# A change to a kernel

A Trainium2 kernel in Tile. Each change is traced through the code before it is run; then its result is given, and at the end why.

## The inputs

From the reference program:

~~~python
D_MODEL = 1024
BATCH = 1
SEQ = 2048
DEPTH = 2
GRID_W = 64
CTX_LEN = 256
N_MIXERS = 2
RMS_EPS = 1e-6
RW_HEAD = 64
RW_WIDTH = D_MODEL
RW_HEADS = RW_WIDTH // RW_HEAD
W_LORA = 64
A_LORA = 64
RW_IN_COLS = 4 * RW_WIDTH + 2 * (W_LORA + A_LORA)
RW_MIX_COLS = 3 * RW_WIDTH + 2 * (W_LORA + A_LORA)
GN_EPS = 64e-5
DA_HEADS = 8
DA_HEAD = 64
DA_VHEAD = 2 * DA_HEAD
DA_QW = DA_HEADS * 2 * DA_HEAD
DA_VW = DA_HEADS * DA_VHEAD
DA_GW = DA_VW
DA_IN_COLS = 2 * DA_QW + DA_VW + DA_GW
SUBLN_EPS = 1e-5
ROPE_THETA = 10000.0
ROPE_FREQS = DA_HEAD // 4
Q_BLOCK = 128
N_A = (DEPTH + 1) // 2
N_B = DEPTH // 2
kernel_name = "hybrid_rwkv7_diffattn_prefix_flow_block"
_drawn_inputs = setup_inputs
def setup_inputs(seed: int = 0) -> dict:
    key = jax.random.key(seed)
    ks = jax.random.split(key, 26)
    f32 = jnp.float32
    nrm = lambda k, shape, s: jax.random.normal(k, shape, f32) * s
    D = D_MODEL
    return {
        "x": nrm(ks[0], (BATCH, SEQ, D), 1.0),
        "c": nrm(ks[1], (BATCH, D), 1.0),
        "ctx": nrm(ks[2], (BATCH, CTX_LEN, D), 1.0),
        "c_ctx": nrm(ks[3], (D,), 1.0),
        "ada_w": nrm(ks[4], (DEPTH, D, 3 * D), 0.5 * D ** -0.5),
        "ada_b": nrm(ks[5], (DEPTH, 3 * D), 0.02),
        "norm_g": 1.0 + nrm(ks[6], (DEPTH, D), 0.02),
        "rw_in": nrm(ks[7], (N_A, D, RW_IN_COLS), D ** -0.5),
        "rw_mu": jax.random.uniform(ks[8], (N_A, RW_MIX_COLS), f32),
        "rw_w0": jax.random.uniform(ks[9], (N_A, 2, RW_WIDTH), f32, minval=-6.0, maxval=-1.0),
        "rw_w2": nrm(ks[10], (N_A, 2, W_LORA, RW_WIDTH), 0.1 * W_LORA ** -0.5),
        "rw_a0": nrm(ks[11], (N_A, 2, RW_WIDTH), 0.1),
        "rw_a2": nrm(ks[12], (N_A, 2, A_LORA, RW_WIDTH), 0.1 * A_LORA ** -0.5),
        "rw_kk": 0.85 + nrm(ks[13], (N_A, RW_WIDTH), 0.05),
        "rw_ka": 1.0 + nrm(ks[14], (N_A, RW_WIDTH), 0.05),
        "rw_rk": nrm(ks[15], (N_A, RW_HEADS, RW_HEAD), 0.1),
        "rw_gn_g": 1.0 + nrm(ks[16], (N_A, RW_WIDTH), 0.02),
        "rw_gn_b": nrm(ks[17], (N_A, RW_WIDTH), 0.02),
        "rw_out": nrm(ks[18], (N_A, RW_WIDTH, D), RW_WIDTH ** -0.5),
        "da_in": nrm(ks[19], (N_B, D, DA_IN_COLS), D ** -0.5),
        "da_qn": 1.0 + nrm(ks[20], (N_B, DA_HEAD), 0.02),
        "da_kn": 1.0 + nrm(ks[21], (N_B, DA_HEAD), 0.02),
        "da_lam": nrm(ks[22], (N_B, 4, DA_HEAD), 0.1),
        "da_subln": 1.0 + nrm(ks[23], (N_B, DA_VHEAD), 0.02),
        "da_out": nrm(ks[24], (N_B, DA_VW, D), DA_VW ** -0.5),
    }
def setup_inputs(seed=0):
    import zlib
    import numpy as np
    out = dict(_drawn_inputs(seed))
    spreads = {}
    factors = {'norm_g': 6.375,
     'rw_w2': 63.92,
     'rw_a0': 7.344,
     'rw_a2': 7.547,
     'rw_gn_g': 64.0,
     'rw_gn_b': 64.0,
     'da_qn': 56.609,
     'da_kn': 64.0,
     'da_lam': 8.0,
     'da_subln': 64.0,
     'rw_kk': 8.0}
    for name, (base, spread) in spreads.items():
        noise = np.random.default_rng([zlib.crc32(name.encode()), seed]).standard_normal(out[name].shape)
        drawn = base * np.exp(spread * noise) if base else spread * noise
        out[name] = jnp.asarray(drawn.astype(out[name].dtype))
    for name, factor in factors.items():
        out[name] = (out[name] * factor).astype(out[name].dtype)
    return out
~~~

## The kernel

This version passes the check below. Parts that the changes do not touch are left out, as marked.

~~~python
import itertools
import math
from contextlib import ExitStack, contextmanager
import numpy as np
import concourse.bass as bass
import concourse.tile as tile
from concourse import mybir
from concourse.masks import make_identity
F32 = mybir.dt.float32
F32R = mybir.dt.float32r
I32 = mybir.dt.int32
AF = mybir.ActivationFunctionType
ALU = mybir.AluOpType
AX = mybir.AxisListType
PSUM = bass.MemoryType.PSUM
DRAM = bass.MemoryType.DRAM
D = 1024
NCTX = 256
NLAT = 2048
T = NCTX + NLAT
KT = 8
CH = 64
NCH = T // CH
NPAIR = 8
HALF_DECAY = 0.5 * math.exp(-0.5)
LAM_INIT = 0.8 - 0.6 * math.exp(-0.3)
RSQRT_SEED = float(0x5F3759DF)
def bcast(ap, dim, n):
    ap = ap.unsqueeze(dim)
    shape = list(ap.shape)
    shape[dim] = n
    return ap.broadcast_to(shape)
# ... lines 33 to 35 left out
def in_order(k, *engines):
# ... lines 37 to 40 left out
    for ins in k.nc.cur_bb.bb.instructions[start:]:
        if ins.engine in engines:
            if ins.engine in last:
                k.tc.add_manual_dep(
# ... lines 45 to 48 left out
def rsqrt_steps(k, pool, s, n, tag, out=None, spread=None):
    nc = k.nc
    p = s.shape[0]
    y = pool.tile([p, n], F32, name=f"{tag}_y")
    t = pool.tile([p, n], F32, name=f"{tag}_t")
    nc.vector.tensor_scalar(y.bitcast(I32), s.bitcast(I32), -0.5, RSQRT_SEED, op0=ALU.mult, op1=ALU.add)
    for it in range(3):
        nc.vector.tensor_tensor(t, y, y, op=ALU.mult)
        nc.vector.scalar_tensor_tensor(t, t, -0.5, s, op0=ALU.mult, op1=ALU.mult)
        if it == 2 and out is not None:
            nc.vector.scalar_tensor_tensor(
                out, bcast(t, 2, spread), 1.5, bcast(y, 2, spread), op0=ALU.add, op1=ALU.mult)
            y = out
        else:
            nc.vector.scalar_tensor_tensor(y, t, 1.5, y, op0=ALU.add, op1=ALU.mult)
        yield y
def rsqrt(*args, **kwargs):
    for y in rsqrt_steps(*args, **kwargs):
        pass
    return y
def split_evac(k, dst_h, dst_l, ps):
    k.nc.scalar.copy(dst_h, ps)
    k.nc.vector.tensor_tensor(dst_l, ps, dst_h.bitcast(F32), op=ALU.subtract)
VEC_A = [("ada_b", 0, 24), ("ada_b", 1, 24), ("norm_g", 0, 8), ("norm_g", 1, 8), ("rw_mu", 0, 26),
         ("rw_w0", 0, 16), ("rw_a0", 0, 16)]
VEC_B = [("rw_kk", 0, 8), ("rw_ka", 0, 8), ("rw_rk", 0, 8), ("rw_gn_g", 0, 8), ("rw_gn_b", 0, 8),
         ("c", 0, 8), ("c_ctx", None, 8), ("da_subln", 0, 1)]
def setup(k, st):
    nc, tc, I = k.nc, k.tc, k.I
    con = st.enter_context(tc.tile_pool(name="con", bufs=1))
    k.con = con
    ident = con.tile([128, 128], F32, name="ident")
    make_identity(nc, ident)
    k.ident = ident
    with tc.tile_pool(name="p0", bufs=1) as p0, tc.tile_pool(name="p0w", bufs=3) as p0w, \
            tc.tile_pool(name="p0ps", bufs=2, space=PSUM) as pps:
        vecs = []
        for tag, lst in (("va", VEC_A), ("vb", VEC_B)):
            rows = p0.tile([128, 128], F32, name=f"rows_{tag}")
# ... lines 88 to 97 left out
            ps = pps.tile([128, 512], F32, name="ps")
            nc.tensor.transpose(ps[:, :128], rows, ident)
            v = con.tile([128, 128], F32, name=tag)
# ... lines 101 to 106 left out
        cv = con.tile([128, KT, 2], F32, name="cv")
        k.cv = cv
        th = p0.tile([128, KT], F32, name="th")
# ... lines 110 to 113 left out
    k.mod = [con.tile([128, 24, 2], F32, name=f"mod{layer}") for layer in range(2)]
# ... lines 115 to 133 left out
    cs = slice(4 * lo, 4 * hi)
# ... lines 135 to 140 left out
def gate_rows(k, layer, which, pool, psum, name):
    nc = k.nc
    ones = pool.tile([128, 128], F32, name="ones")
    nc.vector.memset(ones, 1.0)
    out = pool.tile([128, D], F32, name=name)
    for half in range(2):
        ps = psum()
        for j in range(4):
            dg = pool.tile([128, 128], F32, name="dg", bufs=2)
# ... lines 150 to 154 left out
def norm_rows(k, pool, x, junk):
    nc = k.nc
    ss = pool.tile([128, 1], F32, name="nm_ss")
    nc.scalar.activation(junk.rearrange("p a b -> p (a b)"), x, AF.Square, accum_out=ss)
    nc.vector.tensor_scalar(ss, ss, 1.0 / D, 1e-6, op0=ALU.mult, op1=ALU.add)
    rs = rsqrt(k, pool, ss, 1, "nm")
    nc.vector.tensor_scalar(x, x, rs, None, op0=ALU.mult)
# ... lines 162 to 177 left out
GROUPS = (
# ... lines 179 to 181 left out
)
def src_rows(k, t0, n):
    if t0 < NCTX:
        return k.I["ctx"][0, t0:t0 + n, :]
    return k.I["x"][0, t0 - NCTX:t0 - NCTX + n, :]
def phase1(k):
    nc, tc, I, S = k.nc, k.tc, k.I, k.S
    vec = k.vec
    with ExitStack() as st:
        pool = lambda name, bufs, **kw: st.enter_context(tc.tile_pool(name=name, bufs=bufs, **kw))
# ... lines 192 to 198 left out
        def cvec(name, like):
            return c1.tile([128, like.shape[1]], F32, name=name)
        def derived(name, src, a, b):
            t = cvec(name, src)
            nc.vector.tensor_scalar(t, src, a, b, op0=ALU.mult, op1=ALU.add)
            return t
# ... lines 205 to 214 left out
        bd = c1.tile([128, 128], F32, name="bd")
# ... lines 216 to 218 left out
        bd2 = c1.tile([128, 2], F32, name="bd2")
# ... lines 220 to 222 left out
        smask = c1.tile([128, 13, 64], F32, name="smask")
# ... lines 224 to 227 left out
        for d in range(2):
            e = c1.tile([128, 12, 65], F32, name=f"E1_{d}")
            nc.vector.memset(e[:, :, 0:1] if d == 0 else e[:, :, 64:65], 1.0)
            E1s.append(e)
        bank = lambda pool, name: lambda: pool.tile([128, 512], F32, name=name)
        mmb, msb, uqb = bank(mm, "mmps"), bank(ms, "msps"), bank(uq, "uqps")
        v3 = lambda t: t.rearrange("p (a b) -> p a b", b=64)
        def prepare(i, pool, share):
            x = pool.tile([128, D], F32, name="x")
            nc.sync.dma_start(out=x, in_=src_rows(k, 128 * i, 128))
            h = pool.tile([128, KT, 128], F32, name="ht")
            norm_rows(k, pool, x, h)
            yield
            flip_mod(k, 0, 1 if 128 * i < NCTX else 0, mmb, x, h, share)
            if 128 * i + 127 >= GROUPS[1][1][0][1]:
                nc.sync.dma_start(out=S["ht"][:, :, 128 * i:128 * i + 128], in_=h)
            yield h
        hH = hp.tile([128, KT, 772], F32R, name="hH")
        hL = hp.tile([128, KT, 772], F32R, name="hL")
        with tc.tile_pool(name="p1a", bufs=3) as wa, tc.tile_pool(name="p1f", bufs=7) as xf:
            first = [prepare(i, xf, 4) for i in range(7)]
            acc = [uqb()]
            for j, _ in enumerate(modulation(k, 0, 0, 4, 4, lambda: wa.tile([128, 2048], F32, name="ada"), acc,
                                             lambda: wa.tile([2, 512], F32, name="modrow"), msb)):
# ... lines 252 to 263 left out
        sp = pool("p1s", 1)
        def load_group(g):
            ew, loads, zeros, segs = GROUPS[g]
            for kt in range(KT):
                raw = (xp.tile([128, D], F32, name="x") if kt % 2 == 0 else
                       xp.tile([128, KT, 128], F32, name="ht").rearrange("p a b -> p (a b)"))
                for c in zeros:
                    nc.gpsimd.memset(raw[:, c:c + 1], 0.0)
                for c, t, n in loads:
                    nc.sync.dma_start(out=raw[:, c:c + n], in_=S["ht"][:, kt, t:t + n])
                split_evac(k, hH[:, kt, :ew], hL[:, kt, :ew], raw[:, :ew])
# ... lines 275 to 277 left out
        def weights():
            for col in columns:
                wr = wp.tile([128, KT, 128], F32, name="wr", bufs=1)
                nc.sync.dma_start(out=wr, in_=I["rw_in"][0][:, col:col + 128].rearrange("(a p) c -> p a c", p=128))
                wH = wp.tile([128, KT, 128], F32R, name="wH")
                wL = wp.tile([128, KT, 128], F32R, name="wL")
                split_evac(k, wH, wL, wr)
                ready.append((col, wH, wL))
                return
        def project(col):
            at, wH, wL = ready.pop()
            assert at == col
            weights()
            acc = [mmb() for _ in blocks]
            for kt in range(KT):
                for wt, ht, last in ((wH, hH, False), (wH, hL, False), (wL, hH, True)):
                    for a, (b0, b1) in zip(acc, blocks):
                        nc.tensor.matmul(a[:, :b1 - b0], wt[:, kt, :], ht[:, kt, b0:b1],
                                         start=(kt == 0 and wt is wH and ht is hH), stop=(kt == KT - 1 and last))
            return acc
        def shifted(acc, mi, name, bufs=None):
            U = up.tile([128, 772], F32, name="U")
            for a, (b0, b1) in zip(acc, blocks):
                nc.scalar.copy(U[:, b0:b1], a[:, :b1 - b0])
            m = up.tile([128, 768], F32, name=name, bufs=bufs)
# ... lines 303 to 311 left out
        def streams(d, g, p, pc, thw, tha, kk, km, rm, uks):
# ... lines 313 to 320 left out
            E2 = up.tile([128, 12, 64], F32, name="E2", bufs=1)
            nc.scalar.activation(E2, c3, AF.Exp, scale=-1.0)
            nc.vector.tensor_copy(k.dec[:, d, 12 * g:12 * g + 12, p], E1[:, :, 64] if d == 0 else E1[:, :, 0])
            QR = up.tile([128, 12, 2, 64], F32, name="QR")
            BK = up.tile([128, 12, 2, 64], F32, name="BK")
            nc.vector.tensor_tensor(QR[:, :, d, :], v3(kk), excl, op=ALU.mult)
            nc.vector.tensor_tensor(QR[:, :, 1 - d, :], v3(rm), incl, op=ALU.mult)
            uk = up.tile([128, 768], F32, name="uk")
# ... lines 329 to 339 left out
        def lora_weights(p):
            cs = slice(p * 128, (p + 1) * 128)
            w2 = wp.tile([128, 4, 128], F32, name="w2r", bufs=1)
            for j, (nm, d) in enumerate((("rw_w2", 0), ("rw_w2", 1), ("rw_a2", 0), ("rw_a2", 1))):
                for half in range(2):
                    nc.sync.dma_start(out=w2[half * 64:half * 64 + 64, j, :], in_=I[nm][0, d, :, cs])
            w2H = wp.tile([128, 4, 128], F32R, name="w2H", bufs=1)
            w2L = wp.tile([128, 4, 128], F32R, name="w2L", bufs=1)
            split_evac(k, w2H, w2L, w2)
            w2s.append((w2H, w2L))
        pending = iter(())
        for g in range(len(GROUPS)):
# ... lines 352 to 361 left out
            for j, nm in enumerate(("w", "a")):
# ... lines 363 to 368 left out
                for d in range(2):
                    s = sp.tile([128, 768], F32R, name=f"st_{nm}{d}")
# ... lines 371 to 374 left out
            def lora_out(d, j, w2H, w2L, p):
                nm, bias = (("w", hw0), ("a", ha0))[j]
                dst = up.tile([128, 768], F32, name=f"th{nm}", bufs=2)
                for b in range(2):
                    ps = uqb()
                    bs = slice(384 * b, 384 * b + 384)
                    for h, wt in enumerate((w2H, w2L)):
                        nc.tensor.matmul(ps[:, :384], wt[:, 2 * j + d, :], lora[(nm, d)][:, bs],
                                         start=(h == 0), stop=(h == 1))
                    nc.scalar.activation(dst[:, bs], ps[:, :384], AF.Tanh, scale=0.5,
                                         bias=bias[:, d * 8 + p:d * 8 + p + 1])
                return dst
            for p in range(NPAIR):
# ... lines 388 to 391 left out
                sq = up.tile([128, 768], F32, name="kt", bufs=1)
# ... lines 393 to 404 left out
                ss = up.tile([128, 12], F32, name="ss")
                nc.vector.tensor_scalar(ss, ps[:, :12], 1e-12, None, op0=ALU.add)
                rsb = up.tile([128, 12, 64], F32, name="kt", bufs=1)
# ... lines 408 to 411 left out
                kk = up.tile([128, 768], F32, name="kk", bufs=1)
# ... lines 413 to 424 left out
                sg = up.tile([128, 772], F32, name="sg", bufs=1)
# ... lines 426 to 429 left out
                if p % 2 == 0:
                    vtok = up.tile([128, 6, 2, 2, 64], F32, name="vtok", bufs=1)
# ... lines 432 to 448 left out
                streams(1, g, p, pc, thw[1], tha[1], kk, km, rm, uks)
                def bonus(p, pc, uks, rm, vm, sg, gs, segs):
                    nc.vector.tensor_tensor(uks[0], uks[0], uks[1], op=ALU.add)
                    nc.vector.scalar_tensor_tensor(uks[0], rm, rkv[:, pc], uks[0], op0=ALU.mult, op1=ALU.mult)
# ... lines 453 to 472 left out
ORDER = (list(range(NCH)), list(range(NCTX // CH - 1, -1, -1)) + list(range(NCH - 1, NCTX // CH - 1, -1)))
def causal_masks(k, pool):
    nc = k.nc
    mk = pool.tile([128, 2, 2, 64], F32, name="causal")
# ... lines 477 to 486 left out
def phase2(k):
    nc, tc, S = k.nc, k.tc, k.S
    ident = k.ident
    LO, HI = slice(0, 64), slice(64, 128)
    LEAD = 9
    with ExitStack() as st:
        pool = lambda name, bufs, **kw: st.enter_context(tc.tile_pool(name=name, bufs=bufs, **kw))
# ... lines 494 to 502 left out
        Xs = [c2.tile([128, 16, 64], F32, name=f"X{d}") for d in range(2)]
        U = c2.tile([128, 32, 64], F32, name="U")
        Tt = c2.tile([128, 32, 32], F32, name="Tt")
        Dg = c2.tile([128, 32, 32], F32, name="Dg")
# ... lines 507 to 511 left out
        ring = lambda name, n: [c2.tile(wide, F32, name=f"{name}{i}") for i in range(n)]
        LAs, LBs, BAs, BBs = ring("LA", LEAD + 1), ring("LB", LEAD + 1), ring("BA", 2), ring("BB", 2)
        def load(s):
            d, n = s % 2, ORDER[s % 2][s // 2]
            LA, LB = LAs[s % (LEAD + 1)], LBs[s % (LEAD + 1)]
            BA, BB = BAs[s % 2], BBs[s % 2]
            for t, nm, rows in ((BA, "bk", LO), (LA, "qr", LO), (BB, "bk", HI), (LB, "qr", HI)):
                nc.sync.dma_start(out=t[rows], in_=S[nm][d, n, rows])
            return LA, LB, BA, BB
        def scores(d, par, loaded, A32, E, Pb):
            LA, LB, BA, BB = loaded
            yield LA, LB, Pb
            br, kr = brow[d], krow[d]
            for ab in range(2):
                L, B = ((LA, BA), (LB, BB))[ab]
                for q in range(2):
                    ps = sc.tile([128, 4, 2, 64], F32, name="scps")
# ... lines 529 to 545 left out
        def invert(A32):
            N = ip.tile([128, 32, 32], F32, name="N", bufs=2)
            nc.vector.transpose(N[LO], A32[LO])
            nc.vector.transpose(N[HI].rearrange(ji), A32[HI])
            nc.gpsimd.affine_select(out=N, in_=N, pattern=[[1, 32], [-1, 32]], base=-1, channel_multiplier=0,
                                    compare_op=ALU.is_ge, fill=0.0)
            for m in range(1, 31):
                t = ip.tile([128, 31 - m, m], F32, name="rank1")
                nc.gpsimd.tensor_tensor(t, bcast(N[:, m + 1:32, m], 2, m), bcast(N[:, m, 0:m], 1, 31 - m), op=ALU.mult)
                nc.gpsimd.tensor_tensor(N[:, m + 1:32, 0:m], N[:, m + 1:32, 0:m], t, op=ALU.subtract)
            nc.gpsimd.memset(N.rearrange("p i j -> p (i j)")[:, 0:1024:33], -1.0)
            return N
        def unpack(N):
            lanes = lambda g: slice(32 * g, 32 * g + 32)
            nc.vector.transpose(Tt[lanes(0)].rearrange(ji), N[lanes(0)].rearrange(ji))
            yield
            nc.vector.transpose(Tt[lanes(3)].rearrange(ji), N[lanes(3)])
            yield
            nc.vector.transpose(Dg[LO].rearrange(ji), N[LO])
            yield
            nc.vector.transpose(Dg[HI].rearrange(ji), N[HI].rearrange(ji))
            yield
        parts = ((slice(0, 32), slice(32, 64), slice(32, 64)), (slice(96, 128), slice(64, 96), slice(0, 32)))
        def join_rows(E, par):
            cs = slice(16 * par, 16 * par + 16)
            ps = ch.tile([128, 16, 32], F32, name="chps")
            for h in range(16):
                c = 16 * par + h
                for e, m, uc in parts:
                    nc.tensor.matmul(ps[m, h], E[e, c], Tt[e, c], start=(h == 0), stop=True, skip_group_check=True)
            for e, m, uc in parts:
                nc.scalar.copy(Tt[m, cs], ps[m])
        def join(par):
# ... lines 579 to 584 left out
            ps = ch.tile([128, 16, 32], F32, name="chps")
# ... lines 586 to 592 left out
        def load_keys(q):
            d, n = q % 2, ORDER[q % 2][q // 2]
            t = kp.tile(wide, F32, name="BK")
            nc.sync.dma_start(out=t, in_=S["bk"][d, n])
            return t
        def new_rx(i, d):
            RX = rp.tile([128, 16, 64], F32, name="RX")
            n = ORDER[d][i]
            rows = S["v"][64 * n:64 * n + 64].rearrange("t (h v) -> t h v", v=64)
            nc.sync.dma_start(out=RX[HI, 0:8], in_=rows[:, 0:8])
            nc.sync.dma_start(out=RX[LO, 8:16], in_=rows[:, 8:16])
            return RX
        def turned(BK, KB):
            for q in range(2):
                ps = sc.tile([128, 4, 128], F32, name="scps")
                for j in range(4):
                    nc.tensor.transpose(ps[:, j], f2(BK[:, 4 * q + j]), ident)
                nc.scalar.copy(KB[:, 4 * q:4 * q + 4], ps.rearrange("p j (a c) -> p j a c", a=2))
                yield
        def chain(i, d, par, prep, KB):
# ... lines 613 to 617 left out
            RS = rs.tile([128, 16, 64], F32, name="RS")
# ... lines 619 to 623 left out
            for ab in range(2):
                ps = xo.tile([128, 8, 64], F32, name="xops")
                px.append(ps)
                L = (LA, LB)[ab]
# ... lines 628 to 633 left out
            pa = ch.tile([128, 8, 64], F32, name="chps")
# ... lines 635 to 642 left out
            pS = ch.tile([128, 8, 64], F32, name="chps")
# ... lines 644 to 673 left out
        RX = []
# ... lines 675 to 687 left out
        def spare():
            name, pool = next(turn)
            return pool.tile([128, D], F32, name=name)
        def modulations(parts, space, pool, name):
            bank = lambda: pool.tile([128, 512], F32, name=name)
            for layer, lo, hi in parts:
                yield from modulation(k, layer, lo, hi, 2, space, {lo // 4: bank()}, lambda: space()[0:2, :512], bank)
# ... lines 695 to 700 left out
        with in_order(k, mybir.EngineType.PE, mybir.EngineType.DVE, mybir.EngineType.Activation, mybir.EngineType.Pool):
            for q in range(-LEAD, nq):
# ... lines 703 to 706 left out
                if q >= 0:
                    KB = kp.tile(wide, F32, name="KB")
# ... lines 709 to 722 left out
                if s < nq:
                    if s % 4 == 0:
                        tiles[s // 4] = [ip.tile([128, 32, 32], F32, name="A32", bufs=1),
                                         ip.tile([128, 32, 32], F32, name="E", bufs=2), None]
                    A32, E, _ = tiles[s // 4]
                    if s % 2 == 0:
                        Pb = pb.tile([128, 16, 64], F32, name="Pb")
# ... lines 730 to 739 left out
def split_weights(k, raw_pool, dst_h, dst_l, src, kts=4):
    n = src.shape[1]
    for k0 in range(0, KT, kts):
        raw = raw_pool.tile([128, kts, n], F32, name="wraw")
        k.nc.sync.dma_start(out=raw, in_=src[k0 * 128:(k0 + kts) * 128].rearrange("(a p) c -> p a c", p=128))
        split_evac(k, dst_h[:, k0:k0 + kts], dst_l[:, k0:k0 + kts], raw)
def matmul_split(k, ps, sH, sL, mH, mL, kts=KT):
    for kt in range(kts):
        for s, m, last in ((sH, mH, False), (sH, mL, False), (sL, mH, True)):
            k.nc.tensor.matmul(ps, s(kt), m(kt), start=(kt == 0 and s is sH and m is mH),
                               stop=(kt == kts - 1 and last))
def readout(k):
    nc, tc, S = k.nc, k.tc, k.S
    with ExitStack() as st:
        pool = lambda name, bufs, **kw: st.enter_context(tc.tile_pool(name=name, bufs=bufs, **kw))
# ... lines 755 to 757 left out
        sp = pool("p3s", 2)
        mm = pool("p3mm", 4, space=PSUM)
        tp = pool("p3t", 4, space=PSUM)
        mmb = lambda: mm.tile([128, 512], F32, name="mmps")
        tpb = lambda: tp.tile([128, 512], F32, name="tps")
        flat = lambda t: t.rearrange("p a b -> p (a b)")
        ab = lambda t: t.rearrange("p (a b) v -> p a b v", a=2)
        wH = wp.tile([128, KT, D], F32R, name="woH")
        wL = wp.tile([128, KT, D], F32R, name="woL")
        def rows(i, first):
            ts = slice(128 * i, 128 * i + 128)
            of = xp.tile([128, 16, 64], F32, name="of")
            ob = xp.tile([128, 16, 64], F32, name="ob")
            sgg = xp.tile([128, NPAIR, 128], F32, name="sgg")
            bv = xp.tile([128, NPAIR, 128], F32, name="bv")
# ... lines 773 to 779 left out
            mean = sp.tile([128, 16], F32, name="mean")
# ... lines 781 to 784 left out
            var = sp.tile([128, 16], F32, name="var")
# ... lines 786 to 799 left out
            yH = xp.tile([128, NPAIR, 128], F32R, name="yH")
            yL = xp.tile([128, NPAIR, 128], F32R, name="yL")
            split_evac(k, yH, yL, sgg)
            yield yH, yL
        def product(i, yH, yL):
            which = 1 if 128 * i < NCTX else 0
            x = xp.tile([128, D], F32, name="x", bufs=3)
            nc.sync.dma_start(out=x, in_=src_rows(k, 128 * i, 128))
            for half in range(2):
# ... lines 809 to 812 left out
                t = sp.tile([128, 512], F32, name="gated")
# ... lines 814 to 817 left out
            h = xp.tile([128, KT, 128], F32, name="ht")
# ... lines 819 to 823 left out
        N = T // 128
# ... lines 825 to 827 left out
        def fetch(q):
            raws[q] = [k.raw.tile([128, 4, 256], F32, name="wraw") for _ in range(2)]
            for j, raw in enumerate(raws[q]):
                nc.sync.dma_start(out=raw, in_=k.I["rw_out"][0][512 * j:512 * j + 512, 256 * q:256 * q + 256]
                                  .rearrange("(a p) c -> p a c", p=128))
        def split(q):
            for j, raw in enumerate(raws.pop(q)):
                at = slice(4 * j, 4 * j + 4), slice(256 * q, 256 * q + 256)
                split_evac(k, wH[:, *at], wL[:, *at], raw)
# ... lines 837 to 860 left out
def in_weights(k, pool, n):
    wH = pool.tile([128, KT, 256], F32R, name="wH")
    wL = pool.tile([128, KT, 256], F32R, name="wL")
    cs = slice(256 * (n % 16), 256 * (n % 16) + 256)
    split_weights(k, k.raw, wH, wL, k.I["da_in"][0][:, cs])
    return wH, wL
def in_rows(k, t0):
    raw = k.raw.tile([128, KT, 128], F32, name="hraw")
    k.nc.sync.dma_start(out=raw, in_=k.S["ht"][:, :, t0:t0 + 128])
    return raw
GRP = 1152
GT = GRP // 128
def rope_tables():
    rows = np.repeat(np.arange(NLAT // 64), 64).astype(np.float32)
    cols = np.tile(np.arange(64), NLAT // 64).astype(np.float32)
    inv = (np.float32(10000.0) ** (-np.arange(16, dtype=np.float32) / np.float32(16))).astype(np.float32)
    ang = np.stack([rows[:, None] * inv, cols[:, None] * inv], axis=1)[:, :, None, :]
    out = np.zeros((2, T, 2, 2, 16), np.float32)
    out[0, :NCTX] = 1.0
    out[0, NCTX:] = np.cos(ang)
    out[1, NCTX:] = np.sin(ang) * np.array([1.0, -1.0], np.float32)[:, None]
    return out.reshape(2, T, 64)
def project1(k):
    nc, tc, I, S = k.nc, k.tc, k.I, k.S
    with ExitStack() as st:
        pool = lambda name, bufs, **kw: st.enter_context(tc.tile_pool(name=name, bufs=bufs, **kw))
# ... lines 887 to 893 left out
        for j, nm in enumerate(("da_qn", "da_kn")):
            g = cp.tile([128, 64], F32, name=nm)
# ... lines 896 to 899 left out
        sub = cp.tile([128, 128], F32, name="subln")
        nc.sync.dma_start(out=sub, in_=I["da_subln"].broadcast_to([128, 128]))
        nc.vector.tensor_scalar(sub, sub, 0.5 * (1.0 - LAM_INIT), None, op0=ALU.mult)
        hH = hp.tile([128, KT, GRP], F32R, name="hH")
        hL = hp.tile([128, KT, GRP], F32R, name="hL")
        ready, count = k.ahead, itertools.count(len(k.ahead))
        def weights():
            n = next(count)
            if n < 16 * T // GRP:
                ready.append(in_weights(k, wp if n // 2 % 2 else k.early, n))
        def store(c, t0, out):
            kind = "qqkkvvgg"[c]
            r0 = t0 - NCTX if kind in "qg" else t0
            nc.sync.dma_start(out=S[{"q": "q", "k": "k", "v": "v1", "g": "sg1"}[kind]]
                              [r0:r0 + 128, 512 * (c % 2):512 * (c % 2) + 512], in_=out)
        def normed(c, g, tab, pair):
            n = len(pair)
            sqs = []
            ss = ep.tile([128, 2, 8], F32, name="ss", bufs=2)
            for j, (i, ps) in enumerate(pair):
                sq = ep.tile([128, 8, 64], F32, name="sq")
                nc.scalar.activation(sq.rearrange("p a b -> p (a b)"), ps, AF.Square)
                nc.vector.tensor_reduce(ss[:, j], sq, axis=AX.X, op=ALU.add)
                sqs.append(sq)
            s2 = ss.rearrange("p a b -> p (a b)")[:, :8 * n]
            nc.vector.tensor_scalar(s2, s2, 1.0 / 64, 1e-6, op0=ALU.mult, op1=ALU.add)
            rs = rsqrt(k, ep, s2, 8 * n, f"qk{n}")
            tb = tab[0 if c < 2 else 1]
            ys = []
            for j, (i, ps) in enumerate(pair):
                y = ep.tile([128, 512], F32, name="out")
                y3 = y.rearrange("p (a b) -> p a b", b=64)
                nc.vector.tensor_tensor(y3, ps.rearrange("p (a b) -> p a b", b=64),
                                        bcast(rs[:, 8 * j:8 * j + 8], 2, 64), op=ALU.mult)
                nc.gpsimd.tensor_tensor(sqs[j], y3, bcast(tb[:, 1, i], 1, 8), op=ALU.mult)
                ys.append((y, y3))
            for j, (i, ps) in enumerate(pair):
                nc.vector.tensor_tensor(ys[j][1], ys[j][1], bcast(tb[:, 0, i], 1, 8), op=ALU.mult)
            half2 = lambda t: t.rearrange("p a (b h f) -> p (a b) h f", b=2, h=2)
            for j, (i, ps) in enumerate(pair):
                nc.vector.tensor_tensor(half2(ys[j][1]), half2(ys[j][1]), half2(sqs[j])[:, :, ::-1, :], op=ALU.add)
                store(c, GRP * g + 128 * i, ys[j][0])
        def rotation(g):
            rope = rp.tile([128, 2, GT, 64], F32, name="rope")
            for r in range(2):
                nc.sync.dma_start(out=rope[:, r],
                                  in_=I["rope"][r, GRP * g:GRP * g + GRP].rearrange("(i p) e -> p i e", p=128))
            tab = [rp.tile([128, 2, GT, 64], F32, name=f"tab{j}") for j in range(2)]
            for j in range(2):
                nc.vector.tensor_tensor(tab[j].rearrange("p r i e -> p (r i) e"), rope.rearrange("p r i e -> p (r i) e"),
                                        bcast(gains[j], 1, 2 * GT), op=ALU.mult)
            return tab
        for g in range(T // GRP):
            for c in range(8):
                kind = "qqkkvvgg"[c]
                ws, ready[:] = list(ready), []
                pair = []
                skip = NCTX // 128 if g == 0 else 0
                for at, i in enumerate((*range(skip, GT), *range(skip))):
                    t0 = GRP * g + 128 * i
                    ts = slice(128 * i, 128 * i + 128)
                    if c == 0:
                        raw = k.rows.pop(0) if k.rows else in_rows(k, t0)
                        split_evac(k, hH[:, :, ts], hL[:, :, ts], raw)
                    if c == 0 and at == 1:
                        tab = rotation(g)
                    if at in (GT // 3, 2 * GT // 3):
                        weights()
                    if t0 < NCTX and kind in "qg":
                        continue
                    ps = mm.tile([128, 512], F32, name="mmps")
                    for half, (wH, wL) in enumerate(ws):
                        matmul_split(k, ps[:, 256 * half:256 * half + 256], lambda kt: hH[:, kt, ts],
                                     lambda kt: hL[:, kt, ts], lambda kt: wH[:, kt], lambda kt: wL[:, kt])
                    if kind in "qk":
                        pair.append((i, ps))
# ... lines 976 to 979 left out
                    out = ep.tile([128, 512], F32, name="out")
                    if kind == "v":
                        nc.scalar.copy(out, ps)
                    else:
                        nc.scalar.activation(out, ps, AF.Tanh, scale=0.5)
                        nc.vector.scalar_tensor_tensor(out, out, 1.0, ps, op0=ALU.add, op1=ALU.mult)
                        v = out.rearrange("p (a b) -> p a b", b=128)
                        nc.gpsimd.tensor_tensor(v, v, bcast(sub, 1, 4), op=ALU.mult)
                    store(c, t0, out)
                if pair:
                    normed(c, g, tab, pair)
KTL = T // 128
QTL = NLAT // 128
BANKS = tuple((b, min(b + 512, T)) for b in range(0, T, 512))
CUT = (0, 768, 1536, T)
def attention(k):
    nc, tc, I, S = k.nc, k.tc, k.I, k.S
    with ExitStack() as st:
        pool = lambda name, bufs, **kw: st.enter_context(tc.tile_pool(name=name, bufs=bufs, **kw))
# ... lines 999 to 1004 left out
        op = pool("p5o", 2)
        sp = pool("p5s", 4)
        sc = pool("p5sc", 1, space=PSUM)
        tp = pool("p5t", 2, space=PSUM)
        pv = pool("p5v", 1, space=PSUM)
        lv = cp.tile([128, 4, 64], F32, name="lv")
        nc.sync.dma_start(out=lv.rearrange("p a b -> p (a b)"),
                          in_=I["da_lam"].rearrange("o a b -> o (a b)").broadcast_to([128, 256]))
        ls = cp.tile([128, 2], F32, name="ls")
# ... lines 1014 to 1016 left out
        neglam = cp.tile([128, 1], F32, name="neglam")
        nc.vector.scalar_tensor_tensor(neglam, ls[:, 1:2], -LAM_INIT, ls[:, 0:1], op0=ALU.add, op1=ALU.subtract)
        one = cp.tile([128, 1], F32, name="one")
        nc.vector.memset(one, 1.0)
        heads = {}
        def load_head(h):
            hs = slice(128 * h, 128 * h + 128)
            H = heads[h] = Ctx()
            tile3 = lambda ap: ap[:, hs].rearrange("(j p) e -> p j e", p=128)
            H.kraw = rp.tile([128, KTL, 128], F32, name="kraw", bufs=1)
            nc.sync.dma_start(out=H.kraw, in_=tile3(S["k"]))
            H.q = rp.tile([128, QTL, 128], F32, name="qraw")
            nc.sync.dma_start(out=H.q, in_=tile3(S["q"]))
            H.v = kp.tile([128, KTL, 128], F32, name="v")
            nc.sync.dma_start(out=H.v, in_=tile3(S["v1"]))
            H.sg = rp.tile([128, QTL, 128], F32, name="sg")
            nc.sync.dma_start(out=H.sg, in_=tile3(S["sg1"]))
            H.ks = [kp.tile([128, T], F32R, name=f"ks{c}") for c in range(2)]
            H.o = op.tile([128, QTL, 128], F32, name="o")
            H.ss = op.tile([128, QTL], F32, name="ss")
            H.z0 = op.tile([128, QTL], F32, name="z0")
        def doubled(src, name, bufs):
            t = sp.tile([128, src.shape[1], 2, 64], F32, name=name, bufs=bufs)
            nc.gpsimd.tensor_tensor(t, bcast(src, 2, 2), one.unsqueeze(2).unsqueeze(3).broadcast_to(list(t.shape)), op=ALU.mult)
            return t
        def flip(ps, t):
            for j in range(t.shape[1]):
                nc.tensor.transpose(ps[:, 128 * j:128 * j + 128], t[:, j].rearrange("p a b -> p (a b)"), k.ident)
        def keys(h):
            H = heads[h]
            for c in range(2):
                for b0, b1 in BANKS:
                    k2 = doubled(H.kraw[:, b0 // 128:b1 // 128, 64 * c:64 * c + 64], "k2", 2)
                    yield
                    ps = tp.tile([128, 512], F32, name="tps")
# ... lines 1052 to 1058 left out
        def query(n):
            h, t = divmod(n, QTL)
            q2 = doubled(heads[h].q[:, t].rearrange("p (a b) -> p a b", b=64), "q2", 2)
            yield
            ps = tp.tile([128, 512], F32, name="tps")
            flip(ps, q2)
            yield
            qt = qp.tile([128, 256], F32, name="qt")
            qh = qp.tile([128, 256], F32R, name="qh")
            ql = qp.tile([128, 256], F32R, name="ql")
            nc.scalar.copy(qh, ps[:, :256])
            nc.scalar.copy(qt, ps[:, :256])
            nc.gpsimd.tensor_tensor(ql, qt, qh.bitcast(F32), op=ALU.subtract)
            queries[n] = qh, ql
            yield
        tiles = {}
        def scores(n, c, between):
            h, t = divmod(n, QTL)
            qh, ql = queries[n]
            cs = slice(128 * c, 128 * c + 128)
            mx = sp.tile([128, 5], F32, name=f"mx{c}")
            ps = []
            for b, (b0, b1) in enumerate(BANKS):
                s = sc.tile([128, 512], F32, name=f"sc{b}")
                ps.append(s)
                ks = heads[h].ks[c][:, b0:b1]
                nc.tensor.matmul(s[:, :b1 - b0], qh[:, cs], ks, start=True, stop=False)
                nc.tensor.matmul(s[:, :b1 - b0], ql[:, cs], ks, start=False, stop=True)
                nc.vector.tensor_reduce(mx[:, b:b + 1], s[:, :b1 - b0], axis=AX.X, op=ALU.max)
                if b in between:
                    between[b]()
            m = sp.tile([128, 1], F32, name=f"m{c}")
            nc.vector.tensor_reduce(m, mx, axis=AX.X, op=ALU.max, negate=True)
            return ps, m
        def exponentials(n, c, ps, m):
            if c == 0:
                tiles[n] = [pp.tile([128, T], F32, name="p0", bufs=3), pp.tile([128, T], F32, name="p1")]
            z = sp.tile([128, 5], F32, name=f"z{c}")
            for b, (b0, b1) in enumerate(BANKS):
                nc.scalar.activation(tiles[n][c][:, b0:b1], ps[b][:, :b1 - b0], AF.Exp, bias=m,
                                     accum_out=z[:, b:b + 1])
            return z
        def combine(n, z0, z1):
            h, t = divmod(n, QTL)
            zs = heads[h].z0[:, t:t + 1]
            r = sp.tile([128, 1], F32, name="r")
            nc.vector.tensor_reduce(r, z1, axis=AX.X, op=ALU.add)
            nc.vector.tensor_reduce(zs, z0, axis=AX.X, op=ALU.add)
            nc.vector.reciprocal(r, r)
            nc.vector.scalar_tensor_tensor(r, r, neglam, zs, op0=ALU.mult, op1=ALU.mult)
            P0, P1 = tiles[n]
            for b0, b1 in zip(CUT, CUT[1:]):
                nc.vector.tensor_scalar(P1[:, b0:b1], P1[:, b0:b1], r, None, op0=ALU.mult)
                nc.gpsimd.tensor_tensor(P0[:, b0:b1], P0[:, b0:b1], P1[:, b0:b1], op=ALU.add)
                yield
        def values(n):
            h, t = divmod(n, QTL)
            H = heads[h]
            P0 = tiles.pop(n)[0]
            acc = pv.tile([128, 128], F32, name="pv")
            at = {}
            def transpose(b, eng):
                b0, b1 = BANKS[b]
                ps = tp.tile([128, 512], F32, name="tps")
                for c in range(b0, b1, 128):
                    nc.tensor.transpose(ps[:, c - b0:c - b0 + 128], P0[:, c:c + 128], k.ident)
                at[b] = ap.tile([128, 512], F32, name="at", bufs=4)
                (eng.copy if eng is nc.scalar else eng.tensor_copy)(at[b][:, :b1 - b0], ps[:, :b1 - b0])
            def product(b):
                b0, b1 = BANKS[b]
                for c in range(b0, b1, 128):
                    nc.tensor.matmul(acc, at[b][:, c - b0:c - b0 + 128], H.v[:, c // 128], start=(c == 0),
                                     stop=(c == T - 128))
            def close():
                nc.vector.tensor_copy(H.o[:, t], acc)
            def square():
                sq = sp.tile([128, 128], F32, name="sq", bufs=1)
                nc.scalar.activation(sq, H.o[:, t], AF.Square, accum_out=H.ss[:, t:t + 1])
            return transpose, product, close, square
        def readout1(h):
            H = heads[h]
            rz = sp.tile([128, QTL], F32, name="rz")
            nc.vector.reciprocal(rz, H.z0)
            nc.vector.tensor_tensor(H.ss, H.ss, rz, op=ALU.mult)
            nc.vector.tensor_tensor(H.ss, H.ss, rz, op=ALU.mult)
            nc.vector.tensor_scalar(H.ss, H.ss, 1.0 / 128, 1e-5, op0=ALU.mult, op1=ALU.add)
            yield
            for y in rsqrt_steps(k, sp, H.ss, QTL, "sub"):
                yield
            nc.vector.tensor_tensor(y, y, rz, op=ALU.mult)
            for t0 in range(0, QTL, 4):
                t4 = slice(t0, t0 + 4)
                nc.gpsimd.tensor_tensor(H.o[:, t4], H.o[:, t4], H.sg[:, t4], op=ALU.mult)
                nc.gpsimd.tensor_tensor(H.o[:, t4], H.o[:, t4], bcast(y[:, t4], 2, 128), op=ALU.mult)
                yield
            nc.sync.dma_start(out=S["y"][:, 128 * h:128 * h + 128].rearrange("(j p) e -> p j e", p=128), in_=H.o)
            del heads[h]
        nh = getattr(k, "nheads", 8)
        N = nh * QTL
        load_head(0)
        for _ in keys(0):
            pass
        qs = [query(n) for n in range(N)]
        for _ in qs[0]:
            pass
        for _ in qs[1]:
            pass
        zs = {}
        none = iter(())
        kgen, rgen, square = none, none, None
        skip = lambda *a: None
        with in_order(k, mybir.EngineType.PE, mybir.EngineType.DVE, mybir.EngineType.Activation, mybir.EngineType.Pool):
            for n in range(N + 2):
                h, t = divmod(n, QTL)
                if t == 2 and h + 1 < nh:
                    load_head(h + 1)
                    kgen = keys(h + 1)
# ... lines 1176 to 1179 left out
                if n < N:
                    s0 = scores(n, 0, between)
                else:
                    between[2]()
                    between[3]()
# ... lines 1185 to 1187 left out
                if n < N:
                    z0 = exponentials(n, 0, *s0)
                if n + 2 < N:
                    next(qs[n + 2])
                joint = combine(n - 1, *zs.pop(n - 1)) if 1 <= n <= N else none
                next(joint, None)
                transpose(2, nc.vector)
                next(joint, None)
                product(1)
                if n < N:
                    s1 = scores(n, 1, {})
                if t >= 5:
                    next(kgen, None)
                transpose(3, nc.scalar)
                product(2)
# ... lines 1203 to 1205 left out
                if n + 2 < N:
                    next(qs[n + 2])
                if n < N:
                    zs[n] = z0, exponentials(n, 1, *s1)
                if n + 2 < N:
                    next(qs[n + 2])
                close()
                next(joint, None)
                if t >= 4:
                    next(kgen, None)
                next(rgen, None)
                if n >= 2 and (n - 1) % QTL == 0:
                    square()
                    square = None
                    rgen = readout1((n - 2) // QTL)
            for _ in rgen:
                pass
def finish(k):
    nc, tc, S = k.nc, k.tc, k.S
    with ExitStack() as st:
        pool = lambda name, bufs, **kw: st.enter_context(tc.tile_pool(name=name, bufs=bufs, **kw))
        wp = pool("p6w", 1)
        wr = pool("p6r", 2)
        mp = pool("p6m", 1)
        xp = pool("p6x", 3)
        sp = pool("p6s", 2)
        mm = pool("p6mm", 4, space=PSUM)
        tp = pool("p6t", 3, space=PSUM)
        wH = wp.tile([128, KT, D], F32R, name="woH")
        wL = wp.tile([128, KT, D], F32R, name="woL")
        for q in range(4):
            cs = slice(256 * q, 256 * q + 256)
            split_weights(k, wr, wH[:, :, cs], wL[:, :, cs], k.I["da_out"][0][:, cs])
        gate = gate_rows(k, 1, 0, mp, lambda: mm.tile([128, 512], F32, name="mmps"), "gate")
        for i in range(QTL):
            ts = slice(128 * i, 128 * i + 128)
            y = xp.tile([128, D], F32, name="y")
            x = xp.tile([128, D], F32, name="x")
            nc.sync.dma_start(out=y, in_=S["y"][ts])
            nc.sync.dma_start(out=x, in_=S["x1"][ts])
            yH = xp.tile([128, KT, 128], F32R, name="yH")
            yL = xp.tile([128, KT, 128], F32R, name="yL")
            for half in range(2):
                hs = slice(4 * half, 4 * half + 4)
                ps = tp.tile([128, 4, 128], F32, name="tps")
                for j in range(4):
                    kt = 4 * half + j
                    nc.tensor.transpose(ps[:, j], y[:, kt * 128:(kt + 1) * 128], k.ident)
                split_evac(k, yH[:, hs], yL[:, hs], ps)
            for half in range(2):
                cs = slice(512 * half, 512 * half + 512)
                ps = mm.tile([128, 512], F32, name="mmps")
                matmul_split(k, ps, lambda kt: yH[:, kt], lambda kt: yL[:, kt],
                             lambda kt: wH[:, kt, cs], lambda kt: wL[:, kt, cs])
                t = sp.tile([128, 512], F32, name="gated")
                nc.vector.tensor_tensor(t, ps, gate[:, cs], op=ALU.mult)
                nc.vector.tensor_tensor(x[:, cs], x[:, cs], t, op=ALU.add)
            nc.sync.dma_start(out=k.out[ts], in_=x)
SCRATCH = {
    "ht": [128, KT, T],
# ... lines 1266 to 1278 left out
def block(tc, ins, out):
    with ExitStack() as st:
        k = Ctx()
        k.nc, k.tc, k.I, k.out = tc.nc, tc, ins, out
        dram = st.enter_context(tc.tile_pool(name="scratch", bufs=1, space=DRAM))
        k.S = {name: dram.tile(shape, F32, name=f"s_{name}") for name, shape in SCRATCH.items()}
        setup(k, st)
        k.dec = k.con.tile([128, 2, NCH, NPAIR], F32, name="dec")
        phase1(k)
        phase2(k)
        with tc.tile_pool(name="early", bufs=2) as k.early, tc.tile_pool(name="raw", bufs=2) as k.raw:
# ... lines 1290 to 1294 left out
NAMES = ["x", "c", "ctx", "c_ctx", "ada_w", "ada_b", "norm_g", "rw_in", "rw_mu", "rw_w0", "rw_w2", "rw_a0", "rw_a2",
         "rw_kk", "rw_ka", "rw_rk", "rw_gn_g", "rw_gn_b", "rw_out", "da_in", "da_qn", "da_kn", "da_lam", "da_subln",
         "da_out"]
def kernel(**inputs):
# ... lines 1299 to 1303 left out
    ins = {name: nc.dram_tensor(f"in_{name}_dram", arrays[f"in_{name}_dram"].shape, F32, kind="ExternalInput").ap()
           for name in NAMES + ["rope"]}
    out = nc.dram_tensor("out_0_dram", (1, NLAT, D), F32, kind="ExternalOutput").ap()
# ... lines 1307 to 1311 left out
~~~

## The check

Each version is built for the chip and then run in the instruction-level simulator with its race detector on. The run must end, and the outputs must be finite and agree with the reference within bounds. A version can fail by a data race, a semaphore race, a deadlock, NaN or inf, wrong values, a read of memory that it has not written, or a refusal by the build. The simulator fills memory that was never written with NaN and refuses most reads of bytes that still belong to an earlier tile. Tile gives a tile its slot at its first write; tiles of one tag take their slots in the order in which the code first writes them, while other ready work may be reordered; a deadlock over slots is found when the kernel is built.

## Change 1, to the kernel above

~~~diff
--- before.py
+++ after.py
@@ -1135,24 +1135,28 @@
                 sq = sp.tile([128, 128], F32, name="sq", bufs=1)
                 nc.scalar.activation(sq, H.o[:, t], AF.Square, accum_out=H.ss[:, t:t + 1])
             return transpose, product, close, square
-        def readout1(h):
+        def readout1(h, t0, t1):
             H = heads[h]
-            rz = sp.tile([128, QTL], F32, name="rz")
-            nc.vector.reciprocal(rz, H.z0)
-            nc.vector.tensor_tensor(H.ss, H.ss, rz, op=ALU.mult)
-            nc.vector.tensor_tensor(H.ss, H.ss, rz, op=ALU.mult)
-            nc.vector.tensor_scalar(H.ss, H.ss, 1.0 / 128, 1e-5, op0=ALU.mult, op1=ALU.add)
-            yield
-            for y in rsqrt_steps(k, sp, H.ss, QTL, "sub"):
+            ts = slice(t0, t1)
+            n = t1 - t0
+            rz = sp.tile([128, n], F32, name=f"rz{n}")
+            nc.vector.reciprocal(rz, H.z0[:, ts])
+            ss = sp.tile([128, n], F32, name=f"rss{n}")
+            nc.vector.tensor_tensor(ss, H.ss[:, ts], rz, op=ALU.mult)
+            nc.vector.tensor_tensor(ss, ss, rz, op=ALU.mult)
+            nc.vector.tensor_scalar(ss, ss, 1.0 / 128, 1e-5, op0=ALU.mult, op1=ALU.add)
+            yield
+            for y in rsqrt_steps(k, sp, ss, n, f"sub{n}"):
                 yield
             nc.vector.tensor_tensor(y, y, rz, op=ALU.mult)
-            for t0 in range(0, QTL, 4):
-                t4 = slice(t0, t0 + 4)
-                nc.gpsimd.tensor_tensor(H.o[:, t4], H.o[:, t4], H.sg[:, t4], op=ALU.mult)
-                nc.gpsimd.tensor_tensor(H.o[:, t4], H.o[:, t4], bcast(y[:, t4], 2, 128), op=ALU.mult)
+            for c in range(t0, t1, 4 if t0 == 0 else 2):
+                cs = slice(c, c + (4 if t0 == 0 else 2))
+                eng = nc.gpsimd if c % 4 == 0 else nc.vector
+                eng.tensor_tensor(H.o[:, cs], H.o[:, cs], H.sg[:, cs], op=ALU.mult)
+                eng.tensor_tensor(H.o[:, cs], H.o[:, cs], bcast(y[:, cs.start - t0:cs.stop - t0], 2, 128), op=ALU.mult)
                 yield
-            nc.sync.dma_start(out=S["y"][:, 128 * h:128 * h + 128].rearrange("(j p) e -> p j e", p=128), in_=H.o)
-            del heads[h]
+            nc.sync.dma_start(out=S["y"][128 * t0:128 * t1, 128 * h:128 * h + 128].rearrange("(j p) e -> p j e", p=128),
+                              in_=H.o[:, ts])
         nh = getattr(k, "nheads", 8)
         N = nh * QTL
         load_head(0)
@@ -1163,6 +1167,8 @@
             pass
         for _ in qs[1]:
             pass
+        ends = {QTL * h + QTL - 1: (0, QTL) for h in range(nh - 1)}
+        ends.update({N - 9: (0, QTL - 8), N - 5: (QTL - 8, QTL - 4), N - 1: (QTL - 4, QTL)})
         zs = {}
         none = iter(())
         kgen, rgen, square = none, none, None
@@ -1213,11 +1219,14 @@
                 next(joint, None)
                 if t >= 4:
                     next(kgen, None)
-                next(rgen, None)
-                if n >= 2 and (n - 1) % QTL == 0:
+                for _ in range(2 if n > N - 9 else 1):
+                    next(rgen, None)
+                if n - 2 in ends:
                     square()
                     square = None
-                    rgen = readout1((n - 2) // QTL)
+                    for _ in rgen:
+                        pass
+                    rgen = readout1((n - 2) // QTL, *ends[n - 2])
             for _ in rgen:
                 pass
 def finish(k):
~~~

### Trace

1. Hunks in the diff's order.
   - `readout1(h, t0, t1)`: works on columns t0..t1 of `H.z0`, `H.ss`, `H.o`, `H.sg`. The `p5s` tag `rz` becomes `rz{n}`, `rss{n}` is new, and `sub_*` becomes `sub{n}_*`.
   - The chunk loop takes width 4 or 2 and engine Pool or DVE. The DMA to `S["y"]` covers rows 128·t0..128·t1. `del heads[h]` goes.
   - `ends` is a new table keyed by tile number.
   - The main loop steps `rgen` twice for n > N-9, tests `n - 2 in ends`, drains the old `rgen`, and starts the new one with a range.

2. The table. QTL = 16, `nh` = 8 and N = 128. The comprehension gives keys 15, 31, ..., 111, each (0, 16). The update adds 119: (0, 8), 123: (8, 12), 127: (12, 16). No key repeats. The last head's ranges cover 0..16 once, without gap or overlap.

3. Trigger points. The old test `(n - 1) % QTL == 0` fired at n = 17, 33, ..., 129. The new one fires at n = 17, 33, ..., 113 and then 121, 125, 129. The head index `(n - 2) // QTL` gives 119//16 = 7, 123//16 = 7 and 127//16 = 7. For n = 0 and 1, n-2 is negative and not a key.

4. Is every column read by the readout created at n = 121 already written? `combine(n - 1)` writes `H.z0[:, t]`. At n = 121 it has handled tile 120, so columns 0..8 of head 7 are issued. Its first `next(joint, None)` does the `zs` reduce, before the readout. `close()` at n = 121 serves tile 119, column 7 of `H.o`. That the values closures lag by two is implied by the old trigger at 129, which had to serve tile 127. Then `square()` writes `H.ss[:, 7]`. Columns 0..6 of `H.ss` come from earlier squares.

5. The deferred squares. The lines that assign `square` and call it in ordinary trips are left out. What is visible: `square = None` was already the state at n = 0 and after n = 17, so the left-out code copes with None in the following trip. At n = 17 the square of tile 14 had to be issued before the readout, and the same loop body issues that of tile 118 before n = 121 ends. At n = 125, tile 123 is squared on the spot, and 120..122 by the ordinary path. The closure holds its own `H` and `t`, so an early call cannot hit another column.

6. Steps for heads 0..6, range (0, 16). The generator yields once after the statistics, three times in `rsqrt_steps`, and four times for c = 0, 4, 8, 12. The ninth call issues the DMA. Each chunk has c % 4 == 0, so Pool, width 4, and `y[:, c:c + 4]`. For head 0 these calls fall at n = 18..26, as before. For head 6, started at 113, calls fall at n = 114..119 (six), two at 120 (eight), and the first at 121 ends it. Nothing is left when the drain runs.

7. Steps for head 7. Range (0, 8): n = 8, chunks c = 0 and 4, both Pool, `y[:, 0:4]` and `y[:, 4:8]`. That takes seven calls: two each at n = 122, 123, 124, and the seventh at 125 with the DMA. Range (8, 12): c = 8 on Pool with `y[:, 0:2]`, c = 10 on DVE with `y[:, 2:4]`. Seven calls fall in n = 126..129, ending at 129. Range (12, 16): c = 12 on Pool, c = 14 on DVE. It is created at n = 129 and run out by the final `for _ in rgen`, still inside `in_order`.

8. Can a partial readout spoil columns still to be filled? The old code rewrote `H.ss` in place over all 16 columns. Done at n = 122, that would have read unwritten columns. The new code reads `H.ss[:, ts]` into `ss` and leaves `H.ss` alone. Column 8's square writes `H.ss[:, 8]`, outside 0:8. `close()` for tiles 120..127 writes `H.o[:, 8..15]`, and the readout multiplies and stores columns 0..7. These disjoint bytes in SBUF need no ordering, and any dependency Tile draws wider than that only adds a wait on an earlier instruction.

9. Could such a wait close a cycle under `in_order`? Its body is partly left out, but it chains instructions in program order on PE, DVE, Activation and Pool. Every data dependency added here also points from earlier to later code. `square` on Activation precedes the statistics on DVE, then the Pool and DVE products, then the sync DMA. No backward edge appears.

10. Slots. `p5s` has bufs 4. `rz16`, `rss16`, `sub16_y` and `sub16_t` are taken once per head for heads 0..6, at most one live readout at a time. The size 8 tags are used once, and the size 4 tags twice. Four slots cover all of them without waiting. Giving each size its own tag also keeps shapes consistent.

11. Does the lost `del heads[h]` pin a slot? `o` has 2 buffers in `p5o`, and head 2's first write needs head 0's slot. A release depends on a tile's accessors. Head 0's last accessor is the DMA at n = 26, and head 2's first close is at n = 34. Printed evidence that a kept Python reference does not hold a slot: the `first` and `Xs` style lists prove nothing, since their tiles need no reuse. `acc` in `product`-style code is not kept either. `tiles.pop` does drop its entry. The nearer case is `H` itself: `values` closures and `queries` keep tile references that no printed line deletes, while their pools rotate. The dictionary entry is thus read as bookkeeping only, and no later code looks up an old head to write it.

12. Operand legality. The new DVE products have `H.o[:, 10:12]`, `H.sg[:, 10:12]` and a broadcast of `y[:, 2:4]` to [128, 2, 128], all F32 in SBUF from partition 0. The start quadrants match, so the hang described by the Trainium skill for VectorE inputs in different quadrants does not arise. No PSUM operand goes to Pool.

13. Pool and DVE on neighbouring chunks. Pool takes columns 8:10 and DVE 10:12 of the same `H.o`. They are disjoint, and `y` is only read by both after the DVE product `y * rz`. DVE to Pool gets a generated semaphore. The two DVE products in sequence on `H.o[:, 10:12]` are a same-engine read after write, which Tile also tracks.

14. The store. `S["y"][128 * t0:128 * t1, ...]` rearranged gives [128, t1 - t0, 128], matching `H.o[:, ts]`. For (8, 12) the rows are 1024..1536. The three stores cover rows 0..2048 of head 7's columns. `finish` reads `S["y"][ts]`, a DRAM tile whose writers are tracked.

15. Space. The growth is nine small tags at four buffers: 256 bytes for `rss16`, and eight tags of at most 32 bytes times 4, 1024 bytes. That is about 1.3 KiB per partition. Pool sizes are partly left out, so the total cannot be formed. The printed large tiles come to roughly 180 KiB against about 208 KiB usable.

16. Weighing. The riskiest new access is the statistics read `H.ss[:, ts]` of the readouts created at n = 121 and 125 while the head is unfinished. The `square()` just before it and the non-mutating `ss` tile close it. The remaining doubt is the left-out `square` handling and the removed `del`. No fault was found, so the forecast is that the version passes.

Verdict before the run: it passes the check (chance of passing: 93 in 100).

### Result

The version passed the check.

## Why change 1 passed

A near version produced NaN or inf:

~~~text
NonfiniteError: s_y_69 has 16384 nan elements, 12.5%
~~~

From that version to this one:

~~~diff
--- before.py
+++ after.py
@@ -1169,5 +1169,5 @@
             pass
         ends = {QTL * h + QTL - 1: (0, QTL) for h in range(nh - 1)}
-        ends.update({N - 5: (0, QTL - 4), N - 1: (QTL - 4, QTL)})
+        ends.update({N - 9: (0, QTL - 8), N - 5: (QTL - 8, QTL - 4), N - 1: (QTL - 4, QTL)})
         zs = {}
         none = iter(())
@@ -1220,8 +1220,11 @@
                 if t >= 4:
                     next(kgen, None)
-                next(rgen, None)
+                for _ in range(2 if n > N - 9 else 1):
+                    next(rgen, None)
                 if n - 2 in ends:
                     square()
                     square = None
+                    for _ in rgen:
+                        pass
                     rgen = readout1((n - 2) // QTL, *ends[n - 2])
             for _ in rgen:
~~~

The generator `readout1` issues its store to `S["y"]` only on the call after its last yield, so each readout must be run out before `rgen` is rebound. This rule comes from the code.

In the near version, `N - 5: (0, QTL - 4)` starts a readout at n = 125. It has 1 + 3 + 3 = 7 yields, so the store needs an eighth call. One `next(rgen, None)` per trip at n = 126 to 129 gives four. At n = 129 `rgen` is rebound to `readout1` for 12..16, and the old generator is dropped with its store never issued.

`finish` then reads `S["y"][ts]`. In a 128 × 1024 row tile, head 7's 128 columns are 16384 elements, 12.5%, which matches the message. The message names the buffer, not the missing store; the arithmetic ties them.

Here ranges (0, 8) and (8, 12) need seven calls each. The doubled stepping gives them by n = 125 and n = 129, before each rebinding. `for _ in rgen: pass` runs out any remainder. By count either one alone would suffice with these ranges; neither alone was run. The last range is run out by the final loop.

The trace in hindsight. The forecast was right. Steps 6 and 7 decided it: nine calls for (0, 16), seven for (0, 8) and (8, 12), all made before `rgen` is rebound. Step 16 named the `H.ss[:, ts]` read as riskiest, while the near run broke on an unfinished generator. Step 5 rested on left-out `square` lines. Step 11 was partly a guess about the removed `del heads[h]`. Step 15's "roughly 180 KiB" used pool depths that are not printed. The pass settles these doubts for the build and the simulator only; a chip was not run.

To carry over. When a Python generator that emits instructions is split or started closer to the next one, count its yields against the `next` calls before its variable is rebound, and check that the call issuing the final store is reached.
